# A change to a kernel

A Trainium2 kernel in raw Bass. Each change is traced through the code before it is run; then its result is given, and at the end why.

## The inputs

From the reference program:

~~~python
D_MODEL = 1024
BATCH = 1
SEQ = 128
DEPTH = 2
DEC_BATCH = 1
DEC_SEQ = 512
PAST_LEN = 128
GRID_W = 64
EPS = 1e-6
F_MIN = 1e-20
CHUNK = 64
H_A = 8
DK_A = 128
DV_A = D_MODEL // H_A
F_A = H_A * DK_A
DVT_A = H_A * DV_A
HGRN_IN = F_A + DVT_A + F_A + F_A + DVT_A
H_B = 4
DK_B = D_MODEL // 2 // H_B
DV_B = D_MODEL // H_B
KT_B = H_B * DK_B
DVT_B = H_B * DV_B
QKV_B = 2 * KT_B + DVT_B
GLA_RANK = 16
GATE_NORM = 16.0
CONV_K = 3
GLA_IN = QKV_B + DVT_B + 2 * GLA_RANK
P_HEADS = 8
N_KEYS = 128
N_EXPERTS = N_KEYS * N_KEYS
P_TOPK = 16
P_QDIM = 256
P_HALF = P_QDIM // 2
PEER_CHUNK = 128
N_A = (DEPTH + 1) // 2
N_B = DEPTH // 2
kernel_name = "hybrid_hgrn2_gla_peer_diffusion_step"
f32 = jnp.float32
_drawn_inputs = setup_inputs
def setup_inputs(seed: int = 0) -> dict:
    key = jax.random.key(seed)
    ks = jax.random.split(key, 26)
    nrm = lambda k, shape, s: jax.random.normal(k, shape, jnp.float32) * s
    return {
        "x_prompt": nrm(ks[0], (BATCH, SEQ, D_MODEL), 1.0),
        "x_sample": nrm(ks[1], (DEC_BATCH, DEC_SEQ, D_MODEL), 1.0),
        "state_hgrn": nrm(ks[2], (DEC_BATCH, N_A, 2, H_A, DK_A, DV_A), 0.5),
        "state_gla": nrm(ks[3], (DEC_BATCH, N_B, 2, H_B, DK_B, DV_B), 1.0),
        "c": nrm(ks[4], (DEC_BATCH, D_MODEL), 1.0),
        "c_ctx": nrm(ks[5], (D_MODEL,), 1.0),
        "ada_w": nrm(ks[6], (DEPTH, D_MODEL, 6 * D_MODEL), 0.5 * D_MODEL ** -0.5),
        "ada_b": nrm(ks[7], (DEPTH, 6 * D_MODEL), 0.02),
        "norm1_w": 1.0 + nrm(ks[8], (DEPTH, D_MODEL), 0.02),
        "norm2_w": 1.0 + nrm(ks[9], (DEPTH, D_MODEL), 0.02),
        "final_norm_w": 1.0 + nrm(ks[10], (D_MODEL,), 0.02),
        "hgrn_w_in": nrm(ks[11], (N_A, D_MODEL, HGRN_IN), D_MODEL ** -0.5),
        "hgrn_lb": nrm(ks[12], (N_A, 2, F_A), 0.5),
        "hgrn_gnorm_w": 1.0 + nrm(ks[13], (N_A, DV_A), 0.02),
        "hgrn_w_out": nrm(ks[14], (N_A, DVT_A, D_MODEL), DVT_A ** -0.5),
        "gla_w_in": nrm(ks[15], (N_B, D_MODEL, GLA_IN), D_MODEL ** -0.5),
        "gla_conv_w": nrm(ks[16], (N_B, CONV_K, CONV_K, QKV_B), 1.0 / CONV_K),
        "gla_w_gate": nrm(ks[17], (N_B, 2, GLA_RANK, KT_B), GLA_RANK ** -0.5),
        "gla_b_gate": nrm(ks[18], (N_B, 2, KT_B), 0.1),
        "gla_gnorm_w": 1.0 + nrm(ks[19], (N_B, DV_B), 0.02),
        "gla_w_out": nrm(ks[20], (N_B, DVT_B, D_MODEL), DVT_B ** -0.5),
        "peer_w_q": nrm(ks[21], (DEPTH, D_MODEL, P_HEADS * P_QDIM), D_MODEL ** -0.5),
        "peer_keys": nrm(ks[22], (DEPTH, P_HEADS, 2, N_KEYS, P_HALF), P_HALF ** -0.5),
        "peer_u": nrm(ks[23], (DEPTH, N_EXPERTS, D_MODEL), D_MODEL ** -0.5),
        "peer_v": nrm(ks[24], (DEPTH, N_EXPERTS, D_MODEL), 0.5),
    }
def setup_inputs(seed=0):
    import zlib
    import numpy as np
    out = dict(_drawn_inputs(seed))
    spreads = {}
    factors = {'state_hgrn': 8.0,
     'state_gla': 5.08,
     'norm2_w': 3.202,
     'final_norm_w': 2.923,
     'hgrn_gnorm_w': 5.205,
     'gla_gnorm_w': 8.0}
    for name, (base, spread) in spreads.items():
        noise = np.random.default_rng([zlib.crc32(name.encode()), seed]).standard_normal(out[name].shape)
        drawn = base * np.exp(spread * noise) if base else spread * noise
        out[name] = __import__('jax').numpy.asarray(drawn.astype(out[name].dtype))
    for name, factor in factors.items():
        out[name] = (out[name] * factor).astype(out[name].dtype)
    return out
~~~

## The kernel

This version passes the check below. Parts that the changes do not touch are left out, as marked.

~~~python
import numpy as np
from contextlib import ExitStack
import concourse.bass as bass
from concourse import mybir
F32 = mybir.dt.float32
F32R = mybir.dt.float32r
BF16 = mybir.dt.bfloat16
U32 = mybir.dt.uint32
I32 = mybir.dt.int32
ALU = mybir.AluOpType
ACT = mybir.ActivationFunctionType
AX = mybir.AxisListType
P = 128
D = 1024
DC = D // P
TS, TC = 512, 128
T = TS + TC
NT = T // P
HALF = T // 2
# ... lines 20 to 25 left out
DEPTH = 2
KEYS = 128
TOPK = 16
# ... lines 29 to 35 left out
VEC = {}
def stage_semaphores(nc, stack, suffix):
    made = []
    def sem(name):
        made.append(nc.alloc_semaphore(f"{name}{suffix}"))
        return made[-1]
# ... lines 42 to 45 left out
    return sem
def alone(eng, passed):
    eng.sem_inc(passed, 1)
def halves():
    return [(0, slice(0, HALF)), (1, slice(HALF, T))]
def parts():
    return [(0, slice(0, TS)), (1, slice(TS, T))]
# ... lines 53 to 69 left out
def build_program(nc, a, out, upto=99):
    x_sp = nc.dram_tensor("xT_spill", [P, DC, T], F32, kind="Internal").ap()
# ... lines 72 to 74 left out
    with ctx:
        c = {}
        for name, shape, dt in [
            ("ident", [P, P], F32), ("ones_d", [P, P], F32), ("ones_h", [P, P], F32),
            ("level_mask", [P, (NL + 1), P], BF16), ("scan_f", [P, T], BF16), ("scan_b", [P, T], BF16),
            ("vec", [P, 3 * P], F32), ("mod", [P, DEPTH, 48, 2], F32), ("one", [P, 1], F32),
            ("scale_w", [P, DC, 2], F32), ("lb", [P, 16], F32), ("oml", [P, 16], F32),
        ]:
            c[name] = ctx.enter_context(nc.sbuf_tensor(name, shape, dt))
        with nc.sbuf_tensor("xT", [P, DC, T], F32) as xT:
            setup(nc, a, c, xT, x_sp)
        if upto < 1:
            return
        for layer in range(DEPTH):
            mx = Mixer("gla" if layer % 2 else "hgrn")
            with nc.sbuf_tensor(f"h_hi{layer}", [P, DC, T], F32R) as h_hi, \
                    nc.sbuf_tensor(f"h_lo{layer}", [P, DC, T], F32R) as h_lo:
                norm(nc, c, h_hi, h_lo, x_sp, layer, 0)
                with nc.sbuf_tensor(f"oT{layer}", [P, DC, T], F32) as oT:
                    mixer(nc, a, c, mx, h_hi, h_lo, oT, og_sp, out, layer)
                    mix_out(nc, a, c, mx, h_hi, h_lo, oT, og_sp, x_sp, layer)
                if upto < 2 + 2 * layer:
                    return
                norm(nc, c, h_hi, h_lo, x_sp, layer, 1)
                with nc.sbuf_tensor(f"ctx_index{layer}", [P, 2 * PH * TOPK + GATHERS], I32) as ctx_index, \
                        nc.sbuf_tensor(f"ctx_gate{layer}", [P, PH * TOPK], F32) as ctx_gate:
                    with nc.sbuf_tensor(f"chosen{layer}", [P, 4, PH, NT, TOPK], F32) as chosen:
                        retrieve(nc, a, c, h_hi, h_lo, chosen, layer)
                        route(nc, c, chosen, gates_dram, ctx_index, ctx_gate, layer)
                    experts(nc, a, c, h_hi, h_lo, x_sp, gates_dram, ctx_index, ctx_gate, layer)
                if upto < 3 + 2 * layer:
                    return
        finish(nc, c, x_sp, out)
def vec_rows(a):
    r = lambda ap: ap.rearrange("(n p) -> n p", p=P)
    return [
# ... lines 111 to 118 left out
        ("c_ctx", r(a["c_ctx"]), 8),
        ("pad", None, P - 83),
        ("ada_b", a["ada_b"].rearrange("l (n p) -> (l n) p", p=P), 96),
        ("conv8", a["gla_conv_w"].rearrange("o y x (n p) -> (o y x n) p", p=P)[P:P + 16, :], 16),
        ("pad2", None, 16),
        ("conv", a["gla_conv_w"].rearrange("o y x (n p) -> (o y x n) p", p=P)[0:P, :], P),
    ]
def setup(nc, a, c, xT, x_sp):
    NB = 512
    NBL = 6 * D // NB
    with ExitStack() as s:
        sb = lambda n, sh, dt=F32: s.enter_context(nc.sbuf_tensor(n, sh, dt))
        sem = stage_semaphores(nc, s, "")
        rows = sb("param_rows", [P, 3, P])
        xin = sb("xin", [P, NT, D])
        ada = [sb(f"ada{i}", [P, DC, NB]) for i in range(2)]
        cs = sb("cs", [P, 2, DC])
        sg = sb("sg", [P, 2, DC])
        it_p = sb("it_p", [P, P], I32)
        it_f = sb("it_f", [P, P], I32)
        xorf = sb("xorf", [P, P])
        low = sb("low", [P, P])
# ... lines 141 to 152 stand in the diff
            VEC[name] = col
            if view is not None:
                loads.append((view, col, n))
            col += n
        block = s.enter_context(nc.Block())
        nload = len(loads)
        @block.sync
        def _(sp):
            sp.wait_ge(rows_z, 1)
            for view, col0, n in loads:
                sp.dma_start(rows[col0 % P:col0 % P + n, col0 // P, :], view).then_inc(rows_in, 16)
            for l in range(DEPTH):
                w = a["ada_w"][l].rearrange("(k p) n -> p k n", p=P)
                with sp.Fori(0, NBL // 2) as i:
                    for b in range(2):
                        sp.wait_ge(ada_mm, i * 2 + (l * NBL + b + 1))
                        sp.dma_start(ada[b][:, :, :], w[:, :, bass.ds(i * (2 * NB) + b * NB, NB)]) \
                            .then_inc(ada_in[b], 16)
            sp.wait_ge(ev, 3 + 40 // 4)
            sp.dma_start(x_sp, xT[:, :, :]).then_inc(x_out, 16)
            sp.wait_ge(x_out, 16)
        @block.gpsimd
        def _(pool):
            pool.memset(rows[:, :, :], 0.0)
            pool.drain().then_inc(rows_z, 1)
            pool.iota(it_p[:, :], [[0, P]], base=0, channel_multiplier=1)
            pool.iota(it_f[:, :], [[1, P]], base=0, channel_multiplier=0)
            pool.memset(c["ident"][:, :], 0.0)
# ... lines 181 to 184 left out
            pool.drain()
            pool.affine_select(out=c["ident"][:, :], in_=c["ident"][:, :], compare_op=ALU.not_equal,
                               fill=1.0, base=0, pattern=[[-1, P]], channel_multiplier=1)
            pool.memset(c["scan_f"][:, :].rearrange("p (n t) -> p n t", t=P)[:, :, 0:1], 0.0)
            pool.memset(c["scan_b"][:, :].rearrange("p (n t) -> p n t", t=P)[:, :, P - 1:P], 0.0)
            pool.drain().then_inc(iot, 1)
        @block.scalar
        def _(act):
            act.dma_start(xin[:, 0:NT - 1, :], a["x_sample"].rearrange("o (n p) d -> p (o n) d", p=P)) \
                .then_inc(x_in, 16)
            act.dma_start(xin[:, NT - 1, :], a["x_prompt"].rearrange("o p d -> (o p) d")).then_inc(x_in, 16)
            for g in range(3 + 10):
                act.wait_ge(tr, g + 1)
                if g < 3:
                    act.activation(c["vec"][:, g * P:(g + 1) * P], pt[g % 2][:, 0, :], ACT.Copy).then_inc(ev, 1)
                else:
# ... lines 201 to 210 stand in the diff
            nc.vector.tensor_tensor(it_p[:, :], it_p[:, :], it_f[:, :], ALU.bitwise_xor)
            dve.drain()
            nc.vector.tensor_copy(xorf[:, :], it_p[:, :])
            dve.drain()
            for l, m in enumerate(LEVELS):
                nc.vector.tensor_scalar(low[:, :], xorf[:, :], float(m), None, ALU.is_ge)
                dve.drain()
                nc.vector.scalar_tensor_tensor(c["level_mask"][:, l, :], xorf[:, :], float(2 * m), low[:, :],
                                               ALU.is_lt, ALU.mult)
                dve.drain()
            nc.vector.tensor_scalar(c["level_mask"][:, NL, :], xorf[:, :], 0.0, None, ALU.is_equal)
            dve.wait_ge(ev, 3)
            lbr = c["vec"][:, VEC["lb"]:VEC["lb"] + 16]
            nc.vector.tensor_sub(l0[:, :], lbr, lbr)
            dve.drain().then_inc(vecs, 1)
            dve.wait_ge(vecs, 2)
            nc.vector.reciprocal(l1[:, :], l0[:, :])
            dve.drain()
            nc.vector.tensor_mul(l1[:, :], l0[:, :], l1[:, :])
            dve.drain()
            nc.vector.tensor_sub(c["lb"][:, :], l1[:, :], l1[:, :])
            dve.drain()
            nc.vector.tensor_scalar(c["oml"][:, :], c["lb"][:, :], -1.0, 1.0, ALU.mult, ALU.add)
            dve.wait_ge(sig, 1)
# ... lines 235 to 252 stand in the diff
            pe.wait_ge(iot, 1)
            pe.wait_ge(rows_in, 16 * nload)
            for g in range(3 + 10):
                if g >= 2:
                    pe.wait_ge(ev, g - 1)
                if g < 3:
                    last = nc.tensor.transpose(pt[g % 2][:, 0, :], rows[:, g, :], c["ident"][:, :])
                else:
                    if g == 3:
                        pe.wait_ge(x_in, 32)
                    q = g - 3
                    for k in range(4):
                        kk = 4 * (q % 2) + k
                        last = nc.tensor.transpose(pt[g % 2][:, k, :], xin[:, q // 2, kk * P:(kk + 1) * P],
# ... lines 267 to 282 stand in the diff
        sem = stage_semaphores(nc, s, f"_n{layer}{which}")
        xT = sb("x", [P, DC, T])
# ... lines 285 to 311 stand in the diff
                pe.wait_ge(sq_done, k + 1)
                for i, cols in halves():
                    last = nc.tensor.matmul(ms[i][:, 0:HALF], c["ones_d"][:, :], sq[k % 2][:, cols],
                                            start=(k == 0), stop=(k == DC - 1))
                last.then_inc(summed, 1)
        @block.vector
        def _(dve):
# ... lines 319 to 324 stand in the diff
            dve.drain()
# ... lines 326 to 345 stand in the diff
            last = nc.tensor.matmul(psum, w[:, k, :], x[:, k, cols], start=(k == 0 and w is w_hi and x is x_hi),
                                    stop=(k == DC - 1 and w is w_lo))
    return last
def mixer(nc, a, c, mx, h_hi, h_lo, oT, og_sp, out, layer):
    NV, DV, NCH, TURNS, H = mx.nv, mx.dv, mx.nch, mx.turns, mx.heads
    w_in = a["gla_w_in" if mx.gla else "hgrn_w_in"][0].rearrange("(k p) n -> p k n", p=P)
    s0 = a["state_gla" if mx.gla else "state_hgrn"][0, 0]
    s_new = out[3 if mx.gla else 2][0, 0]
    L, E = len(mx.late), len(mx.early)
    POOL_LEVELS = 3
    DVE_LEVELS = NL - POOL_LEVELS
    NTR = 10 + NT * NV
    NG = (NTR + 7) // 8
    KVR = 4 // NV
    WITH_STATE = [(0, 0), (0, 1), (0, 2), (0, 4), (1, 3), (1, 2), (1, 1), (1, 4)]
    tag = "gla" if mx.gla else "hgrn"
    with ExitStack() as s:
        sb = lambda n, sh, dt=F32: s.enter_context(nc.sbuf_tensor(f"{n}_{tag}", sh, dt))
        sem = stage_semaphores(nc, s, f"_{tag}")
        ps = lambda n, sh: s.enter_context(nc.psum_tensor(f"{n}_{tag}", sh, F32))
# ... lines 366 to 387 left out
        (w_hi_done, w_lo_done, proj, copied, f_ready, ln_done, b_ready, pool_diff, e_ready, exp_done, qk_ready,
         ex_ready, turned, turned_out, kv, s_done, att, masked, o_done, o_out, s_in, s_out, og_done, og_out) = (
            sem(n) for n in ("w_hi_done", "w_lo_done", "proj", "copied", "f_ready", "ln_done", "b_ready",
# ... lines 391 to 393 left out
        weighted, dve_diff, sig_done, q_sig_done, sp_passed, act_passed = (sem(n) for n in
            ("weighted", "dve_diff", "sig_done", "q_sig_done", "sp_passed", "act_passed"))
        w_loaded = [sem(f"w_loaded{i}") for i in range(2)]
        if mx.gla:
            wg = sb("wg", [P, 2, P])
            lowT = sb("lowT", [P, T])
            wg_in, wg_zero, conv_done = (sem(n) for n in ("wg_in", "wg_zero", "conv_done"))
        block = s.enter_context(nc.Block())
# ... lines 402 to 423 left out
        def split_free(h, j):
            last = before(h, j)
            return last if last is None else 1 if last == "low" else chunks_done(h, last[0] * NCH + last[1])
        def used(h, j):
            last = before(h, j)
            return last if last is None else 2 if last == "low" else \
                halves_done(h, last[0] * TURNS + turn_of(last[1]), 1)
        def exponents(tensor_tensor, l):
# ... lines 432 to 435 left out
            rf = bf[:, :, 0, m - 1:m].to_broadcast([P, nb, m])
            rb = bb[:, :, 1, 0:1].to_broadcast([P, nb, m])
# ... lines 438 to 442 left out
        def _(sp):
            def load(h, j):
                if split_free(h, j) is not None:
                    sp.wait_ge(w_lo_done, split_free(h, j))
                    alone(sp, sp_passed)
                sp.dma_start(w_raw[j % 2][:, :, :], w_in[:, :, bass.ds(column(h, j), P)]) \
                    .then_inc(w_loaded[j % 2], 16)
            def load_gates(h):
                for d in range(2):
                    sp.dma_start(wg[96 + 16 * d:112 + 16 * d, d, :],
                                 a["gla_w_gate"][0, d][:, bass.ds(h * P, P)]).then_inc(wg_in, 16)
            def head(h, final):
                sp.wait_ge(o_done, h * NT + 1)
                alone(sp, sp_passed)
                sp.wait_ge(s_out, h * 32 + 32)
                sp.dma_start(S[:, 0, 0, :], s0[0][bass.ds(h, 1)].rearrange("o p v -> p (o v)")).then_inc(s_in, 16)
                sp.dma_start(S[:, 1, 3, :], s0[1][bass.ds(h, 1)].rearrange("o p v -> p (o v)")).then_inc(s_in, 16)
# ... lines 460 to 462 left out
                if mx.gla and not final:
                    sp.wait_ge(proj, halves_done(h, -1, 1))
                    alone(sp, sp_passed)
                    load_gates(h + 1)
                sp.wait_ge(og_done, h + 1)
                sp.dma_start(og_sp[bass.ds(h * NV, NV)].rearrange("n p t -> p n t"), og[:, :, :]).then_inc(og_out, 16)
# ... lines 469 to 472 left out
                for d in range(2):
                    sp.dma_start(s_new[d][bass.ds(h, 1)].rearrange("o p v -> p (o v)"), S[:, d, 4, :]) \
                        .then_inc(s_out, 16)
            sp.sem_inc(s_out, 32)
            sp.sem_inc(og_out, 16)
# ... lines 478 to 485 left out
            with sp.Fori(0, H - 1) as h:
# ... lines 487 to 491 left out
        def _(pool):
# ... lines 493 to 520 left out
            with pool.Fori(0, H - 1) as h:
# ... lines 522 to 524 left out
        def _(act):
            def hi(h, j):
# ... lines 527 to 530 left out
                act.activation(w_hi[b][:, :, :], w_raw[b][:, :, :], ACT.Copy).then_inc(w_hi_done, 1)
# ... lines 532 to 541 left out
            def copy(dst, turn, h, func=ACT.Copy, bias=None):
                for i, cols in halves():
                    act.wait_ge(proj, halves_done(h, turn, i))
                    if bias is not None:
                        alone(act, act_passed)
                    kw = {"bias": bias} if bias is not None else {}
                    act.activation(dst[:, cols], pp[i][:, 0:HALF], func, **kw).then_inc(copied, 1)
            def early(h, n):
                if mx.gla and n >= E:
                    d = n - E
                    bg = VEC["b_gate"] + 4 * d
                    copy(g2[:, d, :], L + n, h, ACT.Identity, bias=c["vec"][:, bass.ds(h + (bg + 1), 1)])
# ... lines 554 to 566 left out
            def head(h, final):
                if mx.gla:
# ... lines 569 to 571 left out
                    act.activation(b2[:, :, :], b2[:, :, :], ACT.Exp, scale=-1.0)
                    act.drain()
                    act.activation(b2[:, :, :], b2[:, :, :], ACT.Ln, bias=c["one"][:, 0:1])
                    act.drain().then_inc(ln_done, 1)
                    dests = [k2[:, 0, :], q[:, :], v[:, 0, :], v[:, 1, :]]
                    def sig(j):
                        act.wait_ge(conv_done, h * 4 + (j + 1))
                        act.activation(t2[:, j % 2, :], dests[j], ACT.Sigmoid).then_inc(sig_done, 1)
                    for j in range(2):
                        sig(j)
# ... lines 582 to 584 left out
                    sig(2)
                    output_gates(h, 1, final)
                    act.drain().then_inc(og_done, 1)
                    sig(3)
                else:
                    act.drain()
                    act.activation(k2[:, :, :], g2[:, :, :], ACT.Sigmoid, scale=-1.0)
                    act.drain()
                    act.activation(g2[:, :, :], g2[:, :, :], ACT.Sigmoid)
                    act.drain().then_inc(sig_done, 1)
                    act.activation(zc[:, 1, :], zc[:, 0, :], ACT.Sigmoid).then_inc(q_sig_done, 1)
# ... lines 596 to 607 left out
                for g in range(NG):
                    n = min(8, NTR - 8 * g)
                    act.wait_ge(turned, h * NG + (g + 1))
                    act.activation(tt[:, 8 * g:8 * g + n, :], pA[g % 2][:, 0:n, :], ACT.Copy).then_inc(turned_out, 1)
# ... lines 612 to 620 left out
                for t in range(NT):
                    act.wait_ge(o_done, h * NT + (1 + t + 1))
                    act.activation(oT[:, bass.ds(h * NV, NV), t * P:(t + 1) * P],
                                   pO[:, 0:NV, :], ACT.Copy).then_inc(o_out, 1)
            act.sem_inc(o_out, 1)
            if mx.gla:
                act.wait_ge(w_loaded[0], 16)
                act.activation(w_hi[0][:, :, :], w_raw[0][:, :, :], ACT.Copy).then_inc(w_hi_done, 1)
                for i, cols in halves():
                    act.wait_ge(proj, i + 1)
                    act.activation(lowT[:, cols], pp[i][:, 0:HALF], ACT.Copy).then_inc(copied, 1)
# ... lines 632 to 635 left out
            with act.Fori(0, H - 1) as h:
# ... lines 637 to 639 left out
        def _(dve):
            def conv(h, j, dst, tap0, zsl):
                nc.vector.tensor_scalar(dst, zsl, tap_ap(h, 1, 1, tap0), None, ALU.mult)
                dve.drain()
                gz = zsl[:, 0:TS].rearrange("p (r w) -> p r w", w=GRID_W)
                gd = dst[:, 0:TS].rearrange("p (r w) -> p r w", w=GRID_W)
# ... lines 646 to 668 left out
            dve.sem_inc(masked, 1)
# ... lines 670 to 765 left out
        def _(pe):
            pe.sem_inc(o_done, 1)
# ... lines 768 to 770 left out
            def project(h, j):
                pe.wait_ge(w_lo_done, chunks_done(h, j))
                for i, cols in halves():
                    free(h, j, i)
                    split_product(nc, pp[i][:, 0:HALF], w_hi[j % 2], w_lo[j % 2], h_hi, h_lo, cols).then_inc(proj, 1)
# ... lines 776 to 785 left out
            def head(h, final):
# ... lines 787 to 791 left out
                for g in range(NG):
                    if g >= 2:
                        pe.wait_ge(turned_out, h * NG + (g - 1))
                    for r in range(min(8, NTR - 8 * g)):
# ... lines 796 to 801 left out
                        last = nc.tensor.transpose(pA[g % 2][:, r, :], src, c["ident"][:, :])
                    last.then_inc(turned, 1)
# ... lines 804 to 823 left out
                for t in range(NT):
# ... lines 825 to 829 left out
                    for vv in range(NV):
                        dst = pO[:, vv, :]
# ... lines 832 to 834 left out
                        for n, (lhsT, rhs) in enumerate(terms):
                            last = nc.tensor.matmul(dst, lhsT, rhs, start=(n == 0), stop=(n == len(terms) - 1))
                    last.then_inc(o_done, 1)
            if mx.gla:
                pe.wait_ge(w_lo_done, 1)
                for i, cols in halves():
                    split_product(nc, pp[i][:, 0:HALF], w_hi[0], w_lo[0], h_hi, h_lo, cols).then_inc(proj, 1)
# ... lines 842 to 846 left out
def mix_out(nc, a, c, mx, h_hi, h_lo, oT, og_sp, x_sp, layer):
# ... lines 848 to 850 left out
    with ExitStack() as s:
        sb = lambda n, sh, dt=F32: s.enter_context(nc.sbuf_tensor(f"{n}_mo{layer}", sh, dt))
        sem = stage_semaphores(nc, s, f"_mo{layer}")
        ps = lambda n, sh: s.enter_context(nc.psum_tensor(f"{n}_mo{layer}", sh, F32))
        xT = sb("x", [P, DC, T])
        og = sb("og", [P, DC, T])
        sg = [sb(f"sg{i}", [P, T]) for i in range(2)]
        sq = [sb(f"sq{i}", [P, T]) for i in range(2)]
        rs = sb("rs", [P, T])
# ... lines 860 to 865 left out
        (x_in, og_in, sig_done, silu_done, sq_done, summed, ms_out, inv, rooted, y_done, hi_done, lo_done,
         w_hi_done, w_lo_done, proj, added, x_out) = (sem(n) for n in (
            "x_in", "og_in", "sig_done", "silu_done", "sq_done", "summed", "ms_out", "inv", "rooted", "y_done",
            "hi_done", "lo_done", "w_hi_done", "w_lo_done", "proj", "added", "x_out"))
        w_loaded = [sem(f"w_loaded{i}") for i in range(2)]
        block = s.enter_context(nc.Block())
        @block.sync
        def _(sp):
            sp.dma_start(og[:, :, :], og_sp.rearrange("k p t -> p k t")).then_inc(og_in, 16)
            sp.dma_start(xT[:, :, :], x_sp).then_inc(x_in, 16)
# ... lines 876 to 881 left out
            sp.dma_start(x_sp, xT[:, :, :]).then_inc(x_out, 16)
            sp.wait_ge(x_out, 16)
        @block.gpsimd
        def _(pool):
            pool.sem_inc(w_lo_done, 2)
# ... lines 887 to 892 left out
        def _(act):
            def hi(b, i):
                act.wait_ge(w_loaded[b], i * 16 + 16)
                act.wait_ge(proj, i * 4 + (2 * b + 2))
                act.activation(w_hi[b][:, :, :], w_raw[b][:, :, :], ACT.Copy).then_inc(w_hi_done, 1)
            act.wait_ge(og_in, 16)
            for k in range(DC):
                if k >= 2:
                    act.wait_ge(silu_done, k - 1)
                act.activation(sg[k % 2][:, :], og[:, k, :], ACT.Sigmoid).then_inc(sig_done, 1)
            for g in range(H):
                for k in range(g * NV, (g + 1) * NV):
                    if k >= 2:
                        act.wait_ge(summed, k - 1)
                    act.activation(sq[k % 2][:, :], oT[:, k, :], ACT.Square).then_inc(sq_done, 1)
                act.wait_ge(inv, g + 1)
                act.activation(rs[:, :], rs[:, :], ACT.Sqrt).then_inc(rooted, 1)
                for k in range(g * NV, (g + 1) * NV):
                    act.wait_ge(y_done, k + 1)
                    act.activation(h_hi[:, k, :], y[k % 2][:, :], ACT.Copy).then_inc(hi_done, 1)
# ... lines 913 to 916 left out
        def _(pe):
            pe.sem_inc(proj, 4)
            for k in range(DC):
                pe.wait_ge(sq_done, k + 1)
                if k % NV == 0 and k:
                    pe.wait_ge(ms_out, k // NV)
                for i, cols in halves():
                    last = nc.tensor.matmul(ms[i][:, 0:HALF], c["ones_d"][:, :], sq[k % 2][:, cols],
                                            start=(k % NV == 0), stop=(k % NV == NV - 1))
                last.then_inc(summed, 1)
            pe.wait_ge(lo_done, DC)
# ... lines 928 to 935 left out
        def _(dve):
            dve.sem_inc(added, 4)
            for k in range(DC):
                dve.wait_ge(sig_done, k + 1)
                nc.vector.tensor_mul(og[:, k, :], og[:, k, :], sg[k % 2][:, :]).then_inc(silu_done, 1)
            for g in range(H):
                dve.wait_ge(summed, (g + 1) * NV)
# ... lines 943 to 946 left out
                dve.drain().then_inc(inv, 1)
                dve.wait_ge(rooted, g + 1)
                for k in range(g * NV, (g + 1) * NV):
# ... lines 950 to 954 left out
                    dve.drain().then_inc(y_done, 1)
                    dve.wait_ge(hi_done, k + 1)
                    nc.vector.tensor_sub(h_lo[:, k, :], y[k % 2][:, :], h_hi[:, k, :].bitcast(F32)) \
                        .then_inc(lo_done, 1)
            dve.wait_ge(x_in, 16)
# ... lines 960 to 971 left out
def retrieve(nc, a, c, h_hi, h_lo, chosen, layer):
# ... lines 973 to 976 left out
    with ExitStack() as s:
        sb = lambda n, sh, dt=F32: s.enter_context(nc.sbuf_tensor(f"{n}_re{layer}", sh, dt))
        sem = stage_semaphores(nc, s, f"_re{layer}")
# ... lines 980 to 996 left out
        w_hi_done, w_lo_done, proj, q_out, k_turned, k_out, scored, read = (sem(n) for n in
            ("w_hi_done", "w_lo_done", "proj", "q_out", "k_turned", "k_out", "scored", "read"))
        w_loaded = [sem(f"w_loaded{i}") for i in range(2)]
        k_loaded = [sem(f"k_loaded{i}") for i in range(2)]
        dve_passed = sem("dve_passed")
# ... lines 1002 to 1013 left out
        def _(pool):
            pool.sem_inc(w_lo_done, 2)
# ... lines 1016 to 1021 left out
        def _(act):
            act.sem_inc(k_out, 1)
            act.sem_inc(q_out, 1)
            with act.Fori(0, PH) as h:
                for b in range(2):
                    act.wait_ge(w_loaded[b], h * 16 + 16)
                    act.wait_ge(proj, h * 4 + (2 * b + 2))
                    act.activation(w_hi[b][:, :, :], w_raw[b][:, :, :], ACT.Copy).then_inc(w_hi_done, 1)
                for b in range(2):
                    act.wait_ge(scored, h * 2 + (b + 1))
                    act.wait_ge(k_turned, h * 2 + (2 + b + 1))
                    act.activation(kT[b][:, :], pk[:, :], ACT.Copy).then_inc(k_out, 1)
                    for i, cols in halves():
                        act.wait_ge(proj, h * 4 + (4 + 2 * b + i + 1))
                        act.activation(qT[b][:, cols], pq[i][:, 0:HALF], ACT.Copy).then_inc(q_out, 1)
        @block.tensor
        def _(pe):
            pe.sem_inc(proj, 4)
            pe.sem_inc(k_turned, 2)
            pe.sem_inc(scored, 2)
            with pe.Fori(0, PH) as h:
                for b in range(2):
                    pe.wait_ge(k_loaded[b], h * 16 + 16)
                    pe.wait_ge(k_out, h * 2 + (1 + b))
                    nc.tensor.transpose(pk[:, :], kraw[b][:, :], c["ident"][:, :]).then_inc(k_turned, 1)
                    pe.wait_ge(w_lo_done, h * 2 + (2 + b + 1))
                    for i, cols in halves():
                        pe.wait_ge(q_out, h * 4 + (1 + (2 * b - 1 + i if b else 0)))
                        split_product(nc, pq[i][:, 0:HALF], w_hi[b], w_lo[b], h_hi, h_lo, cols).then_inc(proj, 1)
# ... lines 1051 to 1053 left out
                    for t in range(NT):
                        last = nc.tensor.matmul(pS[b][:, t, :], qT[b][:, t * P:(t + 1) * P], kT[b][:, :],
                                                start=True, stop=True)
                    last.then_inc(scored, 1)
        @block.vector
        def _(dve):
# ... lines 1060 to 1072 left out
            dve.sem_inc(read, 2)
# ... lines 1074 to 1095 left out
def route(nc, c, chosen, gates_dram, ctx_index, ctx_gate, layer):
# ... lines 1097 to 1101 left out
    with ExitStack() as s:
        sb = lambda n, sh, dt=F32: s.enter_context(nc.sbuf_tensor(f"{n}_ro{layer}", sh, dt))
        sem = stage_semaphores(nc, s, f"_ro{layer}")
# ... lines 1105 to 1124 left out
        iot, sub_done, exp_done, compared, eqd, summed, gated, tr, tr_out, first_hot, second_hot, weighed, mm, staged = (sem(n) for n in
            ("iot", "sub_done", "exp_done", "compared", "eqd", "summed", "gated", "tr", "tr_out", "first_hot",
             "second_hot", "weighed", "mm", "staged"))
        stored = [sem(f"stored{i}") for i in range(2)]
        block = s.enter_context(nc.Block())
        @block.gpsimd
        def _(pool):
            pool.iota(iota16[:, :], [[1, TOPK]], base=0, channel_multiplier=0, allow_small_or_imprecise_dtypes=True)
            pool.iota(iota128[:, :], [[1, P]], base=0, channel_multiplier=0, allow_small_or_imprecise_dtypes=True)
            pool.drain().then_inc(iot, 1)
            def weigh(t):
                for b in range(2):
                    pool.wait_ge(compared, 2 * t + b + 1)
                    ev = eq[b][:, :, :].rearrange("p (h k) r -> p h k r", k=TOPK)
# ... lines 1139 to 1142 left out
            for t in range(NT):
# ... lines 1144 to 1147 left out
                with pool.Fori(0, PER // 2) as i:
                    for b in range(2):
                        pool.wait_ge(first_hot, i * 2 + (t * PER + b + 1))
                        gate = turned[:, 2, bass.ds(i * (2 * UNIT) + (t * P + b * UNIT), UNIT)]
                        pool.tensor_tensor(first[b][:, :, :], first[b][:, :, :],
                                           gate.unsqueeze(2).to_broadcast([P, UNIT, P]), ALU.mult).then_inc(weighed, 1)
        @block.vector
        def _(dve):
# ... lines 1156 to 1179 left out
            dve.wait_ge(iot, 1)
# ... lines 1181 to 1195 left out
            def sums(t):
                for b in range(2):
                    dve.wait_ge(eqd, 2 * t + b + 1)
                    nc.vector.tensor_reduce(found[b][:, t, :], eq[b][:, :, :], AX.X, ALU.add).then_inc(summed, 1)
# ... lines 1200 to 1230 left out
        def _(pe):
            pe.sem_inc(mm, 2)
            def turn(t):
                pe.wait_ge(summed, 2 * t + 2)
# ... lines 1235 to 1237 left out
                for n, src in enumerate((found[0][:, t, :], found[1][:, t, :], gt[:, t].rearrange("p h k -> p (h k)"))):
                    last = nc.tensor.transpose(pt[:, n, :], src, c["ident"][:, :])
                last.then_inc(tr, 1)
            for t in range(NL_T):
                turn(t)
                with pe.Fori(0, PER // 2) as i:
                    for b in range(2):
# ... lines 1245 to 1247 left out
                        for u in range(UNIT):
                            last = nc.tensor.matmul(pg[b][:, u, :], second[b][:, u, :], first[b][:, u, :],
                                                    start=True, stop=True)
                        last.then_inc(mm, 1)
        @block.scalar
        def _(act):
            act.sem_inc(staged, 2)
            act.wait_ge(sub_done, 1)
            act.activation(e[:, :, :, :], e[:, :, :, :], ACT.Exp).then_inc(exp_done, 1)
            def turn_out(t):
                act.wait_ge(tr, t + 1)
                act.activation(turned[:, :, t * P:(t + 1) * P], pt[:, 0:3, :], ACT.Copy).then_inc(tr_out, 1)
            for t in range(NL_T):
                turn_out(t)
                for half in range(2):
# ... lines 1263 to 1265 left out
                    with act.Fori(0, PER_STORE // 2) as i:
                        for b in range(2):
                            act.wait_ge(mm, i * 2 + (2 + first_step + b + 1))
                            act.activation(stage[half][:, :, bass.ds(i * (2 * UNIT) + b * UNIT, UNIT)],
                                           pg[b][:, :, :].rearrange("p t i -> p i t"), ACT.Copy).then_inc(staged, 1)
# ... lines 1271 to 1279 left out
def experts(nc, a, c, h_hi, h_lo, x_sp, gates_dram, ctx_index, ctx_gate, layer):
# ... lines 1281 to 1287 left out
    with ExitStack() as s:
        sb = lambda n, sh, dt=F32: s.enter_context(nc.sbuf_tensor(f"{n}_ex{layer}", sh, dt))
        sem = stage_semaphores(nc, s, f"_ex{layer}")
# ... lines 1291 to 1312 left out
        (turned, u_hi_done, u_lo_done, dotted, gelu_done, coef_done, c_hi_done, c_lo_done, v_hi_done, v_lo_done,
         v_mm, added, x_in, x_out, x_added) = (sem(n) for n in (
            "turned", "u_hi_done", "u_lo_done", "dotted", "gelu_done", "coef_done", "c_hi_done", "c_lo_done",
            "v_hi_done", "v_lo_done", "v_mm", "added", "x_in", "x_out", "x_added"))
        ctx_turned, ctx_read, index_ready, dotted_ctx, gelu_ctx, ctx_done, ctx_back, dve_passed, pool_passed = (sem(n) for n in
            ("ctx_turned", "ctx_read", "index_ready", "dotted_ctx", "gelu_ctx", "ctx_done", "ctx_back", "dve_passed",
             "pool_passed"))
        row_in = [sem(f"row_in{i}") for i in range(GATHERS)]
        u_in, v_in, g_in = ([sem(f"{n}{i}") for i in range(2)] for n in ("u_in", "v_in", "g_in"))
        block = s.enter_context(nc.Block())
        xT = [buf[:, 0:T] for buf in (*u_raw, *v_raw, *rows)]
# ... lines 1324 to 1351 left out
        def _(sp):
            with sp.Fori(0, NE // 2) as i:
                for b in range(2):
                    n = i * 2 + b
                    sp.wait_ge(turned, n + 1)
                    sp.dma_start(u_raw[b][:, :], u_tab[bass.ds(n, 1)].rearrange("o p d -> (o p) d")).then_inc(u_in[b], 16)
                    sp.wait_ge(v_lo_done, n + 1)
                    sp.dma_start(v_raw[b][:, :], v_tab[bass.ds(n, 1)].rearrange("o p d -> (o p) d")).then_inc(v_in[b], 16)
# ... lines 1360 to 1412 left out
        def _(dve):
# ... lines 1414 to 1422 left out
            for g in range(2):
                dve.wait_ge(ctx_turned, g + 1)
                dst = h_ctx[:, 4 * P * g:4 * P * (g + 1)].rearrange("p (k c) -> p k c", c=P)
# ... lines 1426 to 1473 left out
            def last(chunk):
# ... lines 1475 to 1482 left out
                    nc.vector.scalar_tensor_tensor(xT[k][:, cols], y, c["mod"][:, layer, 40 + k, v:v + 1],
                                                   xT[k][:, cols], ALU.mult, ALU.add)
                dve.drain().then_inc(x_added, 1)
        @block.tensor
        def _(pe):
# ... lines 1488 to 1533 left out
            def last(chunk):
# ... lines 1535 to 1540 left out
                last_ = nc.tensor.transpose(pT[k // 4][:, k % 4, :], ctx_acc[:, k * P:(k + 1) * P], c["ident"][:, :])
            last_.then_inc(ctx_back, 1)
def finish(nc, c, x_sp, out):
    with ExitStack() as s:
        sb = lambda n, sh, dt=F32: s.enter_context(nc.sbuf_tensor(f"{n}_fi", sh, dt))
        sem = stage_semaphores(nc, s, f"_fi")
        ps = lambda n, sh: s.enter_context(nc.psum_tensor(f"{n}_fi", sh, F32))
        xT = sb("x", [P, DC, T])
        sq = [sb(f"sq{i}", [P, T]) for i in range(2)]
        rs = sb("rs", [P, T])
# ... lines 1551 to 1553 left out
        x_in, sq_done, summed, inv, rooted, scaled, tr, tr_out, stored = (sem(n) for n in
# ... lines 1555 to 1578 left out
        def _(pe):
            for k in range(DC):
                pe.wait_ge(sq_done, k + 1)
                for i, cols in halves():
                    last = nc.tensor.matmul(ms[i][:, 0:HALF], c["ones_d"][:, :], sq[k % 2][:, cols],
# ... lines 1584 to 1586 left out
            for n in range(2 * NT):
                if n >= 2:
                    pe.wait_ge(tr_out, n - 1)
                for k in range(4):
                    last = nc.tensor.transpose(pt[n % 2][:, k, :],
# ... lines 1592 to 1604 left out
                nc.vector.scalar_tensor_tensor(xT[:, k, :], xT[:, k, :], c["vec"][:, w:w + 1], rs[:, :],
                                               ALU.mult, ALU.mult)
# ... lines 1607 to 1624 left out
~~~

## The check

Each version is built for the chip and then run in the instruction-level simulator with its race detector on. The run must end, and the outputs must be finite and agree with the reference within bounds. A version can fail by a data race, a semaphore race, a deadlock, NaN or inf, wrong values, a read of memory that it has not written, or a refusal by the build. The simulator fills memory that was never written with NaN and refuses most reads of bytes that still belong to an earlier tile.

## Change 1, to the kernel above

~~~diff
--- before.py
+++ after.py
@@ -141,12 +141,15 @@
         l0 = sb("l0", [P, 16])
         l1 = sb("l1", [P, 16])
         pt = [s.enter_context(nc.psum_tensor(f"pt{i}", [P, 4, P], F32)) for i in range(2)]
+        mod_row = [sb(f"mod_row{i}", [P, NB]) for i in range(2)]
+        pc = [s.enter_context(nc.psum_tensor(f"pc{i}", [P, NB // P, 2], F32)) for i in range(2)]
         pa = [s.enter_context(nc.psum_tensor(f"pa{i}", [P, 512], F32)) for i in range(2)]
         rows_in, x_in, consts, tr, ev, vecs, cready = (sem(n) for n in
             ("rows_in", "x_in", "consts", "tr", "ev", "vecs", "cready"))
         ada_in = [sem(f"ada_in{i}") for i in range(2)]
-        ada_mm, mod_done, x_out, iot, sig, rows_z = (sem(n) for n in
-            ("ada_mm", "mod_done", "x_out", "iot", "sig", "rows_z"))
+        pe_passed = sem("pe_passed")
+        ada_mm, row_out, row_turned, mod_done, x_out, iot, sig, rows_z = (sem(n) for n in
+            ("ada_mm", "row_out", "row_turned", "mod_done", "x_out", "iot", "sig", "rows_z"))
         col = 0
         loads = []
         for name, view, n in vec_rows(a):
@@ -201,10 +204,6 @@
                     q = g - 3
                     t, k = q // 2, 4 * (q % 2)
                     act.activation(xT[:, k:k + 4, t * P:(t + 1) * P], pt[g % 2][:, :, :], ACT.Copy).then_inc(ev, 1)
-            act.wait_ge(ev, 3)
-            for v, name in ((0, "c"), (1, "c_ctx")):
-                act.activation(sg[:, v, :], c["vec"][:, VEC[name]:VEC[name] + DC], ACT.Sigmoid)
-            act.drain().then_inc(sig, 1)
         @block.vector
         def _(dve):
             dve.wait_ge(iot, 1)
@@ -235,18 +234,32 @@
             for v, name in ((0, "c"), (1, "c_ctx")):
                 nc.vector.tensor_mul(cs[:, v, :], sg[:, v, :], c["vec"][:, VEC[name]:VEC[name] + DC])
             dve.drain().then_inc(cready, 1)
+            dve.sem_inc(mod_done, 2)
+            NCB = NB // P
             for l in range(DEPTH):
-                bias = c["vec"][:, VEC["ada_b"] + 48 * l:VEC["ada_b"] + 48 * l + 48]
-                for v in range(2):
-                    dve.wait_ge(ada_mm, 2 + NBL * (l + 1))
-                    nc.vector.tensor_add(c["mod"][:, l, :, v], pa[l][:, 0:96].rearrange("p (n v) -> p n v", v=2)[:, :, v],
-                                         bias)
-            dve.drain().then_inc(mod_done, 1)
+                with dve.Fori(0, NBL // 2) as i:
+                    for b in range(2):
+                        dve.wait_ge(row_turned, i * 2 + (2 + l * NBL + b + 1))
+                        bias = c["vec"][:, bass.ds(i * (2 * NCB) + (VEC["ada_b"] + 48 * l + b * NCB), NCB)]
+                        nc.vector.tensor_tensor(c["mod"][:, l, bass.ds(i * (2 * NCB) + b * NCB, NCB), :], pc[b][:, :, :],
+                                                bias.unsqueeze(2).to_broadcast([P, NCB, 2]), ALU.add) \
+                            .then_inc(mod_done, 1)
+            dve.drain()
         @block.scalar
         def _(act):
             act.wait_ge(vecs, 1)
             act.activation(l0[:, :], l0[:, :], ACT.Exp)
             act.drain().then_inc(vecs, 1)
+            act.wait_ge(ev, 3)
+            for v, name in ((0, "c"), (1, "c_ctx")):
+                act.activation(sg[:, v, :], c["vec"][:, VEC[name]:VEC[name] + DC], ACT.Sigmoid)
+            act.drain().then_inc(sig, 1)
+            act.sem_inc(row_out, 2)
+            with act.Fori(0, DEPTH * NBL // 2) as i:
+                for b in range(2):
+                    act.wait_ge(ada_mm, i * 2 + (2 + b + 1))
+                    act.wait_ge(row_turned, i * 2 + (b + 1))
+                    act.activation(mod_row[b][0:2, :], pa[b][0:2, :], ACT.Copy).then_inc(row_out, 1)
         @block.tensor
         def _(pe):
             pe.sem_inc(ada_mm, 2)
@@ -267,16 +280,23 @@
                                                    c["ident"][:, :])
                 last.then_inc(tr, 1)
             pe.wait_ge(cready, 1)
-            for l in range(DEPTH):
-                with pe.Fori(0, NBL // 2) as i:
-                    for b in range(2):
-                        pe.wait_ge(ada_in[b], i * 16 + (16 * (l * NBL // 2) + 16))
-                        for n in range(NB // P):
-                            for k in range(DC):
-                                dst = pa[l][:, bass.ds(i * (4 * NB // P) + (2 * (b * NB // P + n)), 2)]
-                                last = nc.tensor.matmul(dst, ada[b][:, k, n * P:(n + 1) * P], cs[:, :, k],
-                                                        start=(k == 0), stop=(k == DC - 1))
-                        last.then_inc(ada_mm, 1)
+            pe.sem_inc(row_turned, 2)
+            with pe.Fori(0, DEPTH * NBL // 2) as i:
+                for b in range(2):
+                    pe.wait_ge(ada_in[b], i * 16 + 16)
+                    pe.wait_ge(row_out, i * 2 + (b + 1))
+                    for k in range(DC):
+                        last = nc.tensor.matmul(pa[b][0:2, :], cs[:, :, k], ada[b][:, k, :],
+                                                start=(k == 0), stop=(k == DC - 1))
+                    last.then_inc(ada_mm, 1)
+                for b in range(2):
+                    pe.wait_ge(row_out, i * 2 + (2 + b + 1))
+                    pe.wait_ge(mod_done, i * 2 + (b + 1))
+                    alone(pe, pe_passed)
+                    for n in range(NB // P):
+                        last = nc.tensor.transpose(pc[b][:, n, :], mod_row[b][0:2, n * P:(n + 1) * P],
+                                                   c["ident"][0:2, 0:2])
+                    last.then_inc(row_turned, 1)
 def norm(nc, c, h_hi, h_lo, x_sp, layer, which):
     with ExitStack() as s:
         sb = lambda n, sh, dt=F32: s.enter_context(nc.sbuf_tensor(f"{n}_n{layer}{which}", sh, dt))
@@ -285,27 +305,38 @@
         sq = [sb(f"sq{i}", [P, T]) for i in range(2)]
         rs = sb("rs", [P, T])
         y = [sb(f"y{i}", [P, T]) for i in range(2)]
+        z = [sb(f"z{i}", [P, T]) for i in range(2)]
         ms = [s.enter_context(nc.psum_tensor(f"ms{i}_n{layer}{which}", [P, 512], F32)) for i in range(2)]
-        x_in, sq_done, summed, inv, rooted, hi_done, y_done, lo_done = (sem(n) for n in
-            ("x_in", "sq_done", "summed", "inv", "rooted", "hi_done", "y_done", "lo_done"))
+        sq_done, summed, inv, rooted, scaled, hi_done, y_done, lo_done = (sem(n) for n in
+            ("sq_done", "summed", "inv", "rooted", "scaled", "hi_done", "y_done", "lo_done"))
+        x_in = [sem(f"x_in{i}") for i in range(4)]
         block = s.enter_context(nc.Block())
         w0 = VEC["norm2" if which else "norm1"] + 8 * layer
         sh, sc = 24 * which, 24 * which + 8
         @block.sync
         def _(sp):
-            sp.dma_start(xT[:, :, :], x_sp).then_inc(x_in, 16)
+            for i in range(4):
+                sp.dma_start(xT[:, 2 * i:2 * i + 2, :], x_sp[:, 2 * i:2 * i + 2, :]).then_inc(x_in[i], 16)
         @block.scalar
         def _(act):
-            act.wait_ge(x_in, 16)
             for k in range(DC):
+                if k % 2 == 0:
+                    act.wait_ge(x_in[k // 2], 16)
                 if k >= 2:
                     act.wait_ge(summed, k - 1)
                 act.activation(sq[k % 2][:, :], xT[:, k, :], ACT.Square).then_inc(sq_done, 1)
             act.wait_ge(inv, 1)
             act.activation(rs[:, :], rs[:, :], ACT.Sqrt).then_inc(rooted, 1)
+            act.wait_ge(scaled, 1)
             for k in range(DC):
                 act.wait_ge(y_done, k + 1)
-                act.activation(h_hi[:, k, :], y[k % 2][:, :], ACT.Copy).then_inc(hi_done, 1)
+                if k >= 2:
+                    act.wait_ge(lo_done, k - 1)
+                for v, cols in parts():
+                    act.activation(z[k % 2][:, cols], y[k % 2][:, cols], ACT.Identity,
+                                   bias=c["mod"][:, layer, sh + k, v:v + 1], scale=c["scale_w"][:, k, v:v + 1])
+                act.drain()
+                act.activation(h_hi[:, k, :], z[k % 2][:, :], ACT.Copy).then_inc(hi_done, 1)
         @block.tensor
         def _(pe):
             for k in range(DC):
@@ -319,6 +350,7 @@
             for v in range(2):
                 nc.vector.scalar_tensor_tensor(c["scale_w"][:, :, v], c["mod"][:, layer, sc:sc + DC, v], 1.0,
                                                c["vec"][:, w0:w0 + DC], ALU.add, ALU.mult)
+            dve.drain().then_inc(scaled, 1)
             dve.wait_ge(summed, DC)
             for i, cols in halves():
                 nc.vector.tensor_scalar(rs[:, cols], ms[i][:, 0:HALF], EPS, None, ALU.add)
@@ -326,20 +358,19 @@
             nc.vector.reciprocal(rs[:, :], rs[:, :])
             dve.drain().then_inc(inv, 1)
             dve.wait_ge(rooted, 1)
-            def modulate(k):
-                nc.vector.tensor_mul(y[k % 2][:, :], xT[:, k, :], rs[:, :])
-                dve.drain()
-                for v, cols in parts():
-                    nc.vector.tensor_scalar(y[k % 2][:, cols], y[k % 2][:, cols], c["scale_w"][:, k, v:v + 1],
-                                            c["mod"][:, layer, sh + k, v:v + 1], ALU.mult, ALU.add)
-                dve.drain().then_inc(y_done, 1)
-            modulate(0)
+            for i in range(4):
+                dve.wait_ge(x_in[i], 16)
+            def normalise(k):
+                if k >= 2:
+                    dve.wait_ge(hi_done, k - 1)
+                nc.vector.tensor_mul(y[k % 2][:, :], xT[:, k, :], rs[:, :]).then_inc(y_done, 1)
+            normalise(0)
             for k in range(DC):
                 if k + 1 < DC:
-                    modulate(k + 1)
+                    normalise(k + 1)
                 dve.wait_ge(hi_done, k + 1)
-                nc.vector.tensor_sub(h_lo[:, k, :], y[k % 2][:, :], h_hi[:, k, :].bitcast(F32))
-                dve.drain()
+                nc.vector.tensor_sub(h_lo[:, k, :], z[k % 2][:, :], h_hi[:, k, :].bitcast(F32)).then_inc(lo_done, 1)
+            dve.drain()
 def split_product(nc, psum, w_hi, w_lo, x_hi, x_lo, cols):
     for k in range(DC):
         for w, x in ((w_hi, x_hi), (w_hi, x_lo), (w_lo, x_hi)):
~~~

### Trace

1. The hunks, in order.
 - Setup allocations: two SBUF `mod_row` [128, 512], two PSUM `pc` [128, 4, 2], and semaphores `pe_passed`, `row_out`, `row_turned`.
 - First scalar block: the two sigmoids and the `sig` increment leave.
 - Vector block: the two whole-layer adds from `pa[l]` become a loop of adds from `pc[b]`, with `mod_done` counted per add.
 - Second scalar block: it takes the sigmoids and a copy loop `pa[b]` to `mod_row[b]`.
 - Tensor block: 512-column matmuls into `pa[b][0:2]`, then transposes into `pc[b]`.
 - `norm` allocations: `z` (two buffers), `scaled`, and `x_in` split in four.
 - `norm` sync, scalar and vector blocks: four loads; the scale and shift move to ScalarE; `normalise` replaces `modulate`.

2. Constants: D = 1024, NB = 512, NBL = 6144/512 = 12, NB // P = 4, DEPTH * NBL // 2 = 12 trips. SBUF growth is 2 * 2048 = 4096 bytes a partition in setup and 2 * 640 * 4 = 5120 in `norm`. Setup's large tensors (`xT` 20480, `xin` 20480, `ada` 32768) stay far below the limit. In `norm`, `h_hi`, `h_lo` and `x` take 61440 bytes and the rest is small. Space is no concern.

3. The moved sigmoid: can it lock with `vecs`? ScalarE runs 13 evacuations, then `act.wait_ge(vecs, 1)`, Exp, `vecs` to 2, then the sigmoids and `sig`. VectorE increments `vecs` after `dve.wait_ge(ev, 3)`, waits for 2, and only after the `lb` work reaches `dve.wait_ge(sig, 1)`. Nothing before `vecs` 1 needs `sig`. The sigmoids read `c["vec"]`, which ScalarE wrote in groups 0 to 2, behind `act.wait_ge(ev, 3)`. Closed.

4. Loading `ada[b]`. SP waits `ada_mm >= i * 2 + (l * NBL + b + 1)`. With PE's initial 2, block g needs 2 + (g - 1) = g + 1, the matmuls of block g - 2. For l = 1, i = 0, b = 0, g = 12: the wait is 13, so blocks 0 to 10 have finished, and block 10 was the last user of buffer 0. PE now waits `ada_in[b] >= i * 16 + 16` for i in 0..11. Each b gets 6 + 6 = 12 loads, so the last wait is 192 = 12 * 16. Two loads of one buffer are never in flight on one semaphore, because the next needs the matmul that waited for the former.

5. `pa[b]`. Matmul trip i waits `row_out >= 2i + b + 1`. ScalarE gives 2 first, so this means copy (i - 1, b) is done: 2 + 2(i - 1) + b + 1. At i = 0 it needs 1 or 2, at i = 5, b = 1 it needs 12, at i = 11, b = 1 it needs 24. ScalarE waits `ada_mm >= 2i + 2 + b + 1`, the very matmul group. In the first trip 3 and 4, in the last 25 and 26; PE ends at 2 + 24 = 26. Ordered both ways.

6. `mod_row[b]`. The copy waits `row_turned >= 2i + b + 1`, transposes (i - 1, b), with PE's initial 2. The transposes wait `row_out >= 2i + 2 + b + 1`, copy (i, b). Only rows 0:2 are written and only `mod_row[b][0:2, ...]` is read, so the unwritten 126 rows do not matter.

7. `pc[b]`. PE waits `mod_done >= 2i + b + 1`; VectorE gives 2, so this is add (i - 1, b). VectorE waits `row_turned >= i * 2 + (2 + l * NBL + b + 1)`. At l = 0, i = 0, b = 0 it is 3; at l = 1, i = 5, b = 1 it is 10 + 2 + 12 + 2 = 26, PE's final count. The increments on each of these semaphores come from one engine. The second `b` loop of PE waits only on copies of matmuls already issued in the same trip and on adds of the previous trip. No cycle exists.

8. Operand legality. Matmul: stationary `cs[:, :, k]` [128, 2], moving `ada[b][:, k, :]` [128, 512], output [2, 512] fp32, which is 2048 bytes, one bank if `pa` starts on a bank. Transpose: input [2, 128], identity `ident[0:2, 0:2]`, output [128, 2]; all start at partition 0. VectorE's add has one PSUM input and one SBUF input. A DMA never touches `pc` or `pa`.

9. Do banks collide? PE writes `pc[1]` while VectorE may read `pc[0]`, and writes `pa[1]` while ScalarE may read `pa[0]`. The Trainium skill's PSUM page says two engines on one bank and quadrant raise a collision. Each `pc` is only 4 * 2 * 4 = 32 bytes and stands before `pa`. If tensors were packed byte by byte, the two `pc` would share a bank and `pa` would straddle two. If each starts a bank, the count is 2 + 2 + 2 = 6 of 8 and all are apart. The printed lines do not show how `psum_tensor` places a tensor smaller than a bank. The habit of declaring `ms` as [P, 512] for 320 columns is a hint of caution, not proof of packing. This stays the open risk and no fault can be shown from it.

10. Values. `mod_row` row v, column n * 128 + p, becomes `pc[p, n, v]`. The destination is `c["mod"][:, l, i * 8 + b * 4 ...]`, last 44 to 47 of 48. The bias index is `VEC["ada_b"] + 48 * l + i * 8 + b * 4`, four columns broadcast over v. This is the former layout. Accumulation uses `start=(k == 0)` over eight chunks into a bank with one open group, and the transposes do not accumulate. `dve.drain()` ends the adds before the next stage reads `mod`.

11. `norm`, loads. Slice i carries chunks 2i and 2i + 1, each with its own semaphore. ScalarE waits `x_in[k // 2]` at even k; VectorE waits all four before `normalise(0)`. Every read is covered.

12. `norm`, `scale_w`. VectorE writes it, then `dve.drain().then_inc(scaled, 1)`; ScalarE waits `scaled` before its first Identity. The bias and scale are [128, 1] SBUF operands, which the ScalarE page allows. `rs` passes by `inv` and `rooted` as before.

13. `norm`, `y`. At k = 0 and 1 no wait is needed. At k = 2 VectorE waits `hi_done >= 1`: ScalarE has finished both Identity passes of chunk 0, since `act.drain()` precedes the Copy that increments. At k = 7 it waits for 6, chunk 5, the former user of `y[1]`. `y_done` is now on the multiply itself, which the next engine may rely on.

14. `norm`, `z`. ScalarE writes `z[k % 2]` after `lo_done >= k - 1`, the subtraction of chunk k - 2. Its own Copy from that buffer is earlier than `hi_done`, on which that subtraction waited. Within a chunk `act.drain()` separates the Identity writes from the Copy's read. VectorE reads `z` and `h_hi` after `hi_done >= k + 1`. Both column parts, 0:512 and 512:640, are written.

15. `norm`, progress: VectorE issues multiplies 0 and 1, waits `hi_done` 1, subtracts chunk 0; then multiply 2, `hi_done` 2, subtract 1. ScalarE's chunk 2 needs `y_done` 3 and `lo_done` 1, both earlier. The last trip has k = 7: `lo_done` 6 and `y_done` 8. No lock. `h_lo` is now the residue of `z`, the same quantity `h_hi` rounds, so the split is kept.

16. Weighing. All counts close, all new reads have an ordered writer, and the arithmetic is the former one in another layout. The riskiest new access is VectorE's read of `pc[b]` beside PE's transposes into the other `pc`. Its bytes are ordered by `pe.wait_ge(mod_done, i * 2 + (b + 1))` and `dve.wait_ge(row_turned, ...)`, with bank placement the one remaining doubt. The forecast is a pass.

Verdict before the run: it passes the check (chance of passing: 76 in 100).

### Result

The version passed the check.

## Why change 1 passed

A near version deadlocked:

~~~text
DeadlockException: Deadlock detected!
simulate(): machine quiescent with 6 timeline(s) still parked — deadlock:
  Core 0: PE waits for DVE, DVE waits for ACT, ACT waits for PE.
  The program has branches, so an instruction said to be still to come may never run.
  Core 0: PE is stuck at I-409 (EventSemaphore, just after kernel.py:278): cready (Sem106) is 0 and must be >= 1. DVE I-246 (Drain, just after kernel.py:244) would add 1, but comes 9 instructions after I-236, where DVE is stuck.
[cut]
~~~

From that version to this one:

~~~diff
--- before.py
+++ after.py
@@ -148,4 +148,5 @@
             ("rows_in", "x_in", "consts", "tr", "ev", "vecs", "cready"))
         ada_in = [sem(f"ada_in{i}") for i in range(2)]
+        pe_passed = sem("pe_passed")
         ada_mm, row_out, row_turned, mod_done, x_out, iot, sig, rows_z = (sem(n) for n in
             ("ada_mm", "row_out", "row_turned", "mod_done", "x_out", "iot", "sig", "rows_z"))
@@ -204,14 +205,4 @@
                     t, k = q // 2, 4 * (q % 2)
                     act.activation(xT[:, k:k + 4, t * P:(t + 1) * P], pt[g % 2][:, :, :], ACT.Copy).then_inc(ev, 1)
-            act.wait_ge(ev, 3)
-            for v, name in ((0, "c"), (1, "c_ctx")):
-                act.activation(sg[:, v, :], c["vec"][:, VEC[name]:VEC[name] + DC], ACT.Sigmoid)
-            act.drain().then_inc(sig, 1)
-            act.sem_inc(row_out, 2)
-            with act.Fori(0, DEPTH * NBL // 2) as i:
-                for b in range(2):
-                    act.wait_ge(ada_mm, i * 2 + (2 + b + 1))
-                    act.wait_ge(row_turned, i * 2 + (b + 1))
-                    act.activation(mod_row[b][0:2, :], pa[b][0:2, :], ACT.Copy).then_inc(row_out, 1)
         @block.vector
         def _(dve):
@@ -260,4 +251,14 @@
             act.activation(l0[:, :], l0[:, :], ACT.Exp)
             act.drain().then_inc(vecs, 1)
+            act.wait_ge(ev, 3)
+            for v, name in ((0, "c"), (1, "c_ctx")):
+                act.activation(sg[:, v, :], c["vec"][:, VEC[name]:VEC[name] + DC], ACT.Sigmoid)
+            act.drain().then_inc(sig, 1)
+            act.sem_inc(row_out, 2)
+            with act.Fori(0, DEPTH * NBL // 2) as i:
+                for b in range(2):
+                    act.wait_ge(ada_mm, i * 2 + (2 + b + 1))
+                    act.wait_ge(row_turned, i * 2 + (b + 1))
+                    act.activation(mod_row[b][0:2, :], pa[b][0:2, :], ACT.Copy).then_inc(row_out, 1)
         @block.tensor
         def _(pe):
@@ -292,4 +293,5 @@
                     pe.wait_ge(row_out, i * 2 + (2 + b + 1))
                     pe.wait_ge(mod_done, i * 2 + (b + 1))
+                    alone(pe, pe_passed)
                     for n in range(NB // P):
                         last = nc.tensor.transpose(pc[b][:, n, :], mod_row[b][0:2, n * P:(n + 1) * P],
~~~

The riskiest point is the place of the new copy loop in ScalarE's stream, which runs in order. In the passing version ScalarE evacuates 13 groups, then runs `act.wait_ge(vecs, 1)`, Exp and `act.drain().then_inc(vecs, 1)`, then the sigmoids, and only then the loop with `act.wait_ge(ada_mm, i * 2 + (2 + b + 1))`.

In the near version the loop stood before Exp. Its first wait needs `ada_mm` at 3. PE gives 2 up front, and the third comes only after `pe.wait_ge(cready, 1)`. VectorE raises `cready` after `dve.wait_ge(vecs, 2)`, and the second `vecs` increment is the one after Exp, behind the blocked loop. The message prints this ring: PE waits for DVE, DVE for ACT, ACT for PE, with `cready` at 0. The wait at I-236 is cut off. It is likely `vecs`, since `dve.wait_ge(sig, 1)` stands only about three instructions before the `cready` drain, not nine.

The deciding rule comes from the code and the message: a wait blocks everything later on the same engine. Exp before the loop breaks the ring. The message does not bear on `alone(pe, pe_passed)`.

The trace in hindsight. The forecast was right. Step 3 came closest: it orders `vecs` 1, Exp, `vecs` 2, sigmoids and `sig`, and so closes half of the ring. It does not place the copy loop against Exp. Step 7's "No cycle exists" follows only the loop's own semaphores and leaves out `cready` and `vecs`, so its conclusion is true but not fully argued. 

Step 16 names the `pc[b]` read as riskiest, while the near run broke on ScalarE's order. Step 9 left bank placement to unseen builder behaviour; the pass settles only that the simulator reported no collision, not what the chip does. The new `alone(pe, pe_passed)` went unexamined, and its removal by itself was not run.

To carry over. When a counted copy loop is added to an engine's stream, follow its first wait back through every other engine and check that no needed increment stands later in the same stream, here `vecs` after Exp.
